# A change to a kernel

A Trainium2 kernel in raw Bass. Each change is traced through the code before it is run; then its result is given, and at the end why.

## The inputs

From the reference program:

~~~python
D_MODEL = 1024
BATCH = 1
SEQ = 256
DEPTH = 2
DEC_BATCH = 1
DEC_SEQ = 256
PAST_LEN = 128
HEAD_DIM = 64
N_Q_HEADS = 8
N_KV_HEADS = 2
Q_PER_KV = N_Q_HEADS // N_KV_HEADS
ATTN_WIDTH = N_Q_HEADS * HEAD_DIM
KV_WIDTH = N_KV_HEADS * HEAD_DIM
WINDOW = 128
ATTN_BLOCK = 128
KEY_SPAN = ATTN_BLOCK + 2 * WINDOW
ROPE_THETA = 10000.0
SSD_HEADS = 16
SSD_HEAD_DIM = 64
SSD_WIDTH = SSD_HEADS * SSD_HEAD_DIM
SSD_GROUPS = 2
SSD_HEADS_PER_GROUP = SSD_HEADS // SSD_GROUPS
SSD_STATE = 128
SSD_CONV = 5
SSD_CHUNK = 128
XBC_WIDTH = SSD_WIDTH + 2 * SSD_GROUPS * SSD_STATE
MIX_WIDTH = ATTN_WIDTH + SSD_WIDTH
IN_PROJ_WIDTH = ATTN_WIDTH + 2 * KV_WIDTH + SSD_WIDTH + XBC_WIDTH + 2 * SSD_HEADS
D_FF = 2816
FFN_CONV = 3
DEEPNORM_ALPHA = (2 * DEPTH) ** 0.25
DEEPNORM_BETA = (8 * DEPTH) ** -0.25
EPS = 1e-5
MASK_VALUE = -1e30
kernel_name = "hymba_style_bidir_ssd_swa_encoder"
_drawn_inputs = setup_inputs
def setup_inputs(seed: int = 0) -> dict:
    key = jax.random.key(seed)
    ks = jax.random.split(key, 24)
    f32 = jnp.float32
    nrm = lambda k, shape: jax.random.normal(k, shape, dtype=f32)
    dt0 = jnp.exp(jax.random.uniform(ks[9], (DEPTH, 2, SSD_HEADS), dtype=f32,
                                     minval=math.log(1e-3), maxval=math.log(1e-1)))
    return {
        "x_prompt": nrm(ks[0], (BATCH, SEQ, D_MODEL)),
        "x_sample": nrm(ks[1], (DEC_BATCH, DEC_SEQ, D_MODEL)),
        "ln_in_g": 1.0 + 0.02 * nrm(ks[2], (D_MODEL,)),
        "ln_in_b": 0.02 * nrm(ks[3], (D_MODEL,)),
        "w_in": nrm(ks[4], (DEPTH, D_MODEL, IN_PROJ_WIDTH)) * D_MODEL ** -0.5,
        "attn_sink": 0.5 * nrm(ks[5], (DEPTH, N_Q_HEADS)),
        "ssd_conv_w": nrm(ks[6], (DEPTH, SSD_CONV, XBC_WIDTH)) * SSD_CONV ** -0.5,
        "ssd_conv_b": 0.02 * nrm(ks[7], (DEPTH, XBC_WIDTH)),
        "ssd_a_log": jnp.log(jax.random.uniform(ks[8], (DEPTH, 2, SSD_HEADS), dtype=f32, minval=1.0, maxval=16.0)),
        "ssd_dt_bias": dt0 + jnp.log(-jnp.expm1(-dt0)),
        "ssd_d": 1.0 + 0.02 * nrm(ks[10], (DEPTH, SSD_HEADS)),
        "ssd_norm_g": 1.0 + 0.02 * nrm(ks[11], (DEPTH, SSD_WIDTH)),
        "w_out": nrm(ks[12], (DEPTH, MIX_WIDTH, D_MODEL)) * (MIX_WIDTH ** -0.5 * DEEPNORM_BETA),
        "ln1_g": 1.0 + 0.02 * nrm(ks[13], (DEPTH, D_MODEL)),
        "ln1_b": 0.02 * nrm(ks[14], (DEPTH, D_MODEL)),
        "w_up": nrm(ks[15], (DEPTH, D_MODEL, 2 * D_FF)) * D_MODEL ** -0.5,
        "ffn_conv_w": nrm(ks[16], (DEPTH, FFN_CONV, D_FF)) * FFN_CONV ** -0.5,
        "ffn_conv_b": 0.02 * nrm(ks[17], (DEPTH, D_FF)),
        "w_down": nrm(ks[18], (DEPTH, D_FF, D_MODEL)) * (D_FF ** -0.5 * DEEPNORM_BETA),
        "ln2_g": 1.0 + 0.02 * nrm(ks[19], (DEPTH, D_MODEL)),
        "ln2_b": 0.02 * nrm(ks[20], (DEPTH, D_MODEL)),
    }
def setup_inputs(seed=0):
    import zlib
    import numpy as np
    out = dict(_drawn_inputs(seed))
    spreads = {}
    factors = {'attn_sink': 8.0,
     'ssd_conv_b': 4.431,
     'ssd_d': 8.0,
     'ssd_norm_g': 6.741,
     'ffn_conv_b': 8.0}
    for name, (base, spread) in spreads.items():
        noise = np.random.default_rng([zlib.crc32(name.encode()), seed]).standard_normal(out[name].shape)
        drawn = base * np.exp(spread * noise) if base else spread * noise
        out[name] = __import__('jax').numpy.asarray(drawn.astype(out[name].dtype))
    for name, factor in factors.items():
        out[name] = (out[name] * factor).astype(out[name].dtype)
    return out
~~~

## The kernel

This version passes the check below. Parts that the changes do not touch are left out, as marked.

~~~python
from contextlib import ExitStack
import numpy as np
import concourse.bass as bass
from concourse import mybir
F32 = mybir.dt.float32
F32R = mybir.dt.float32r
ALU = mybir.AluOpType
ACT = mybir.ActivationFunctionType
AX_X = mybir.AxisListType.X
P = 128
DEPTH, D_MODEL, SEQ, NSEQ = 2, 1024, 256, 2
TOK = NSEQ * SEQ
BLK = 128
NBLK = TOK // BLK
HEAD = 64
QPK = 4
SSD_HEADS, SSD_WIDTH, STATE = 16, 1024, 128
HPG = 8
D_FF = 2816
CT = D_MODEL // P
FT = D_FF // P
ALPHA = (2 * DEPTH) ** 0.25
EPS = 1e-5
MASK = -1e30
SCALE = HEAD ** -0.5
U_DT = 0
U_K, U_V, U_Q = 1, 2, 3
U_CONV = 7
N_CONV = 12
U_Z = U_CONV + N_CONV
U_OUT = 27
N_OUT = 12
U_UP = U_OUT + N_OUT
U_DOWN = U_UP + 2 * FT
UNITS = U_DOWN + FT
RING = 5
AHEAD = RING - 1
LAST = 3
FINAL = 4
PM = {}
PF = {}
def _columns(table, widths):
    at = 0
    for name, w in widths:
        table[name] = (at, at + w)
        at += w
    return at
PM_W = _columns(PM, [("conv_w", N_CONV * 5), ("conv_b", N_CONV), ("norm_g", CT), ("sink", 8),
                     ("a_log", 32), ("dt_bias", 32), ("d_col", CT)])
PF_W = _columns(PF, [("conv_w", FT * 3), ("conv_b", FT), ("ln1_g", CT), ("ln1_b", CT),
                     ("ln2_g", CT), ("ln2_b", CT)])
CN = {}
CN_W = _columns(CN, [("ident", P), ("eps", 1), ("ln_g", CT), ("ln_b", CT), ("upper", P), ("lower", P), ("after", P),
                     ("before", P), ("cos", SEQ), ("sin", SEQ),
                     ("delta", HPG), ("neg_low", 1), ("is_a", 1), ("is_b", 1), ("a_of", 2), ("b_of", 2), ("cap", P), ("fold", 32)])
PAIRS = [(g, t) for g in range(2) for t in range(NBLK)]
PRODS = [(i, kind) for i in range(len(PAIRS)) for kind in ("fwd", "bwd", "off")]
CN_HEAD = CN["upper"][0]
ATTN = [(t, m) for t in range(NBLK) for m in range(2)]
A0 = 8
TOP = float(np.finfo(np.float32).max)
# ... lines 62 to 157 left out
SCHED = mixer_schedule()
FIRST_BANK = 2
PAIR_BANK = (2, 0, 4, 6)
TP_BANKS = ((2, 3, 0, 1), (4, 5, 6, 7))
NORMS = 2 * DEPTH + 1
def unit_bank(n):
    return FIRST_BANK + n if n < 2 else n % 2
def trunk(nc, x_in, units, pm_d, pf_d, cn_d, gb_d, h_d, y_d):
    ctx = ExitStack()
    with ctx:
        def sb(name, shape, dt=F32):
            return ctx.enter_context(nc.sbuf_tensor(name, shape, dt))
        def sem(name):
            return ctx.enter_context(nc.semaphore(name))
        STEP = 2048
        sb("to_step", [P, -(-nc.sbuf_base // STEP) * STEP - nc.sbuf_base], mybir.dt.uint8)
        raw = sb("raw", [P, RING, 1024])
        wlo = nc.alloc_sbuf_tensor_at("wlo", [P, RING, 1024], F32R, offset=nc.sbuf_base - RING * 4096)
        whi = sb("whi", [P, RING, 1024], F32R)
        hhi = sb("hhi", [P, CT, TOK], F32R)
        hlo = sb("hlo", [P, CT, TOK], F32R)
        KB = 1024
        ARENA_KB = 106
# ... lines 181 to 198 left out
        def at(name, kb, shape, dtype=F32, start=None):
            return nc.alloc_sbuf_tensor_at(name, shape, dtype, offset=(base if start is None else start) + int(kb * KB))
# ... lines 201 to 243 left out
        ps = ctx.enter_context(nc.psum_tensor("ps", [P, 8, 512], F32))
        def f(view):
            return view.bitcast(F32)
        def cst(name, lo=0, hi=None):
            a, b = CN[name]
            return cn[:, a + lo:(b if hi is None else a + hi)]
        def pmc(name, lo=0, hi=None):
            a, b = PM[name]
            return pm[:, a + lo:(b if hi is None else a + hi)]
# ... lines 253 to 257 left out
        unit_hi, unit_split, unit_used = sem("unit_hi"), sem("unit_split"), sem("unit_used")
# ... lines 259 to 278 left out
        rms_sq, rms_pair, rms_mm, rms_std = sem("rms_sq"), sem("rms_pair"), sem("rms_mm"), sem("rms_std")
        rms_high, rms_low = sem("rms_high"), sem("rms_low")
        ssd_normed, sh_done, sl_done = sem("ssd_normed"), sem("sh_done"), sem("sl_done")
        acc_done, ln_sum, ln_mu, ln_var = sem("acc_done"), sem("ln_sum"), sem("ln_mu"), sem("ln_var")
        ln_std, ln_rstd, ln_normed = sem("ln_std"), sem("ln_rstd"), sem("ln_normed")
        ln_table, ln_half = sem("ln_table"), sem("ln_half")
        tp_full, fm_even, fm_odd, ln_hi = sem("tp_full"), sem("fm_even"), sem("fm_odd"), sem("ln_hi")
        h_spilled, h_loaded, gb_loaded, affined = sem("h_spilled"), sem("h_loaded"), sem("gb_loaded"), sem("affined")
        y_scaled, y_ready = sem("y_scaled"), sem("y_ready")
        h_low, h_lows, entry_low = sem("h_low"), sem("h_lows"), sem("entry_low")
        entry_cols, entry_tp = sem("entry_cols"), sem("entry_tp")
        glu_center, glu_taps, glu_silu = sem("glu_center"), sem("glu_taps"), sem("glu_silu")
        glu_done, glu_hi, glu_ready = sem("glu_done"), sem("glu_hi"), sem("glu_ready")
        aux_use, y_use = {}, {}
        aux_free, y_free = [], []
        aux_counted, y_counted = {}, {}
        def take(use, free, counted, key, releases, counts=True):
            use[key] = len(free)
            free.append(releases)
            if counts:
                counted[key] = len(counted) + 1
# ... lines 300 to 325 left out
        AUX_N, Y_N = len(aux_counted), len(y_counted)
        def aux_bank(key):
            return 6 + aux_use[key] % 2
        def y_bank(key):
            return 4 + y_use[key] % 2
        def wait_aux_free(eng, L, key):
            n = aux_use[key] - 2
            if n >= 0:
                for s, per, count in aux_free[n]:
                    eng.wait_ge(s, L * per + count)
        def wait_y_free(eng, L, key):
            n = y_use[key] - 2
            if n >= 0:
                for s, per, count in y_free[n]:
                    eng.wait_ge(s, L * per + count)
        def wait_aux_full(eng, L, key):
            eng.wait_ge(aux_full, L * AUX_N + aux_counted[key])
        def wait_y_full(eng, L, key):
            eng.wait_ge(y_full, L * Y_N + y_counted[key])
        def unit(L, n):
            return L * UNITS + n
        def wait_high(eng, idx, s, j):
            eng.wait_ge(ln_hi, (idx * NSEQ + s) * 4 + j + 1)
        def wait_low(eng, idx, s, j):
            if idx == 0 and s == 0:
                eng.wait_ge(entry_low, j + 1)
            elif idx == 0:
                eng.wait_ge(h_low, j + 1)
            elif j < 2:
                eng.wait_ge(h_low, (idx * NSEQ + s) * 2 + j + 1)
            else:
                eng.wait_ge(h_lows, ((idx - 1) * NSEQ + s) * 2 + j - 1)
        def summed(idx, t):
            return idx * NBLK + max(idx - 1, 0) + t + 1 + (1 if idx and t == NBLK - 1 else 0)
        def transposed(s, c):
            return ps[:, TP_BANKS[s][c // 2], (c % 2) * SEQ:(c % 2 + 1) * SEQ]
        def pair_of(x, s, j):
            return x[:, 2 * j:2 * j + 2, token_cols(s)]
        def dt_raw(m):
            return raw[:, m % RING, 0:CT * 32].rearrange("p (c n) -> p c n", n=32)
        def dt_part(w, m, low):
            return w[:, m % RING, :].rearrange("p (c n) -> p c n", n=P)[:, :, 32 * low:32 * low + 32]
        def token_cols(s):
            return slice(s * SEQ, (s + 1) * SEQ)
        def norm_columns(idx):
            if idx == 0:
                return cst("ln_g"), cst("ln_b")
            which = "ln1" if idx % 2 else "ln2"
            (g0, g1), (b0, b1) = PF[which + "_g"], PF[which + "_b"]
            return pf[:, g0:g1], pf[:, b0:b1]
        block = ctx.enter_context(nc.Block())
        @block.sync
        def _(sp_eng):
            def load(m):
                if m >= RING:
                    sp_eng.wait_ge(unit_used, m - RING + 1)
                if m % UNITS == U_DT:
                    sp_eng.dma_start(raw[:, m % RING, 0:CT * 32], units[m][:, 0:CT * 32]).then_inc(raw_loaded[m % RING], 16)
                else:
                    sp_eng.dma_start(raw[:, m % RING, :], units[m]).then_inc(raw_loaded[m % RING], 16)
            def load_gb(idx):
                sp_eng.dma_start(gb[:], gb_d[idx].unsqueeze(0).broadcast_to((P, 2, D_MODEL))).then_inc(gb_loaded, 16)
            for t in range(2):
                sp_eng.dma_start(hb[:, t, :], x_in[t]).then_inc(x_loaded[t], 16)
            sp_eng.dma_start(cn[:, 0:CN_HEAD], cn_d[:, 0:CN_HEAD]).then_inc(cn_head, 16)
            load(0)
            load(1)
            for t in range(2, NBLK):
                sp_eng.dma_start(hb[:, t, :], x_in[t]).then_inc(x_loaded[t], 16)
            load(2)
            sp_eng.dma_start(cn[:, CN_HEAD:CN_W], cn_d[:, CN_HEAD:CN_W]).then_inc(cn_loaded, 16)
            for m in range(3, RING):
                load(m)
            for L in range(DEPTH):
                for n in range(UNITS):
                    if n == U_OUT + RING:
                        wait_aux_full(sp_eng, L, ("SD", 7))
                        load_gb(2 * L)
                        sp_eng.wait_ge(gated, L * 8 + 8)
                        sp_eng.wait_ge(seg_full, L * 16 + 16)
                        sp_eng.wait_ge(h_spilled, L * 16 + 16)
                        sp_eng.dma_start(ha[:], h_d).then_inc(h_loaded, 16)
                    if unit(L, n) >= RING:
                        load(unit(L, n))
                    if n == RING + 3:
                        sp_eng.wait_ge(ln_normed, L * 2 * NBLK + NBLK)
                        sp_eng.dma_start(h_d, hb[:]).then_inc(h_spilled, 16)
                    if n == U_DOWN + RING + 1:
                        wait_low(sp_eng, 2 * L + 1, 1, 1)
                        wait_low(sp_eng, 2 * L + 1, 1, 3)
                        load_gb(2 * L + 1)
            sp_eng.wait_ge(affined, (NORMS - 1) * 2 * NBLK)
            load_gb(NORMS - 1)
            for t in range(NBLK):
                for half in range(2):
                    cols = slice(half * 512, (half + 1) * 512)
                    sp_eng.wait_ge(y_ready, 2 * t + half + 1)
                    sp_eng.dma_start(y_d[t][:, cols], hb[:, t, cols]).then_inc(y_stored, 16)
            sp_eng.wait_ge(y_stored, NBLK * 2 * 16)
        @block.gpsimd
        def _(pool):
            def lows(idx):
                for s in range(NSEQ):
                    first = idx == 0 and s == 0
                    for j in () if idx == 0 and s else range(4) if first else (2, 3):
                        pool.wait_ge(ln_hi, (idx * NSEQ + s) * 4 + j + 1)
                        nc.gpsimd.tensor_tensor(pair_of(hlo, s, j), hfm[:, 2 * j:2 * j + 2, :], f(pair_of(hhi, s, j)),
                                                ALU.subtract).then_inc(entry_low if first else h_lows, 1)
            nc.gpsimd.memset(avg[:], 1.0 / D_MODEL).then_inc(avg_set, 1)
            for L in range(DEPTH):
                if L:
                    wait_low(pool, 2 * L, 1, 1)
                    wait_low(pool, 2 * L, 1, 3)
                else:
                    pool.wait_ge(x_loaded[1], 16)
                pool.dma_start(pm[:], pm_d[L]).then_inc(pm_loaded, 16)
                pool.dma_start(pf[:], pf_d[L]).then_inc(pf_loaded, 16)
                if L == 0:
                    lows(0)
                nc.gpsimd.memset(ln_dt[:, :, :, 1, :], 0.0).then_inc(ln_zeroed, 1)
                nc.gpsimd.memset(la_sides[:, 512:528], 0.0).then_inc(ln_zeroed, 1)
                nc.gpsimd.memset(f(off_w[:]), 0.0).then_inc(off_zeroed, 1)
                pool.wait_ge(pm_loaded, L * 16 + 16)
                for what, i in SCHED:
                    if what == "AN":
                        pool.wait_ge(as_den, L * 8 + i + 1)
                        for kt in range(2):
                            keys = sc[i % 2][:, :, kt * P:(kt + 1) * P]
                            nc.gpsimd.tensor_tensor(keys, keys, ast[:, i % 2, 5, :].unsqueeze(2).broadcast_to((P, QPK, P)),
                                                    ALU.mult).then_inc(as_norm, 1)
                    elif what == "XS":
                        if i == 8:
                            pool.wait_ge(cb_done, L * 8 + 8)
                        pool.wait_ge(silu_done, L * N_CONV + i + 1)
                        c = i - 4
                        nc.gpsimd.tensor_tensor(x_d[c // 4][:, c % 4, :], xsc[:, i % 2, :],
                                                pmc("d_col", c, c + 1).broadcast_to((P, TOK)), ALU.mult).then_inc(xd_done, 1)
                    elif what == "MV":
                        if i == 0:
                            pool.wait_ge(cum_done, L + 1)
                            pool.wait_ge(as_full, L * 8 + 8)
                        elif i == 2:
                            wait_y_full(pool, L, ("AP", 6, 1))
                        elif i == 3:
                            wait_aux_full(pool, L, ("AV", 3))
                        nc.gpsimd.tensor_tensor(heads[i][:],
                                                cum_a[:, i * P:(i + 1) * P].unsqueeze(1).broadcast_to((P, HPG, P)),
                                                cst("delta").unsqueeze(2).broadcast_to((P, HPG, P)),
                                                ALU.mult).then_inc(heads_done, 1)
                lows(2 * L + 1)
                if L < DEPTH - 1:
                    lows(2 * L + 2)
        @block.scalar
        def _(act):
            A = nc.scalar.activation
            def split(m):
                if m < DEPTH * UNITS:
                    act.wait_ge(raw_loaded[m % RING], (m // RING) * 16 + 16)
                    if m % UNITS == U_DT:
                        A(dt_part(whi, m, 0), dt_raw(m), ACT.Copy).then_inc(unit_hi, 1)
                    else:
                        A(whi[:, m % RING, :], raw[:, m % RING, :], ACT.Copy).then_inc(unit_hi, 1)
            def squares(idx, t):
                act.wait_ge(ln_mu, (idx - 1) * NBLK + t + 1)
                A(junk[:], hb[:, t, :], ACT.Square, bias=st[:, t, 1:2], accum_out=st[:, t, 2:3]).then_inc(ln_var, 1)
                act.wait_ge(ln_var, (idx - 1) * NBLK + t + 1)
                A(st[:, t, 3:4], st[:, t, 2:3], ACT.Sqrt, scale=1.0 / D_MODEL, bias=cst("eps")).then_inc(ln_std, 1)
            def root_first(t):
                act.wait_ge(ln_sum, t + 1)
                A(st[:, t, 3:4], st[:, t, 2:3], ACT.Sqrt, bias=cst("eps")).then_inc(ln_std, 1)
            def wide(idx, s, j):
                gam, bet = norm_columns(idx)
# ... lines 498 to 508 left out
            def high(idx, s, j):
                if j % 2:
                    act.wait_ge(fm_odd, (idx * NSEQ + s) * 4 + j + 1)
                else:
                    act.wait_ge(fm_even, (idx * NSEQ + s) * 4 + j + 2)
                A(pair_of(hhi, s, j), hfm[:, 2 * j:2 * j + 2, :], ACT.Copy).then_inc(ln_hi, 1)
            def highs(idx, s):
                wide(idx, s, 1)
                high(idx, s, 0)
                high(idx, s, 1)
                high(idx, s, 2)
                wide(idx, s, 3)
                high(idx, s, 3)
# ... lines 522 to 535 left out
            def root_table():
                A(spare[:], cst("eps"), ACT.Sqrt).then_inc(ln_table, 1)
# ... lines 538 to 550 left out
            act.wait_ge(avg_set, 1)
            A(avg_r[:], avg[:], ACT.Copy).then_inc(as_const, 1)
            A(big_i[:], ident, ACT.Copy, scale=MASK / SCALE).then_inc(as_const, 1)
            A(cut[:], cst("after"), ACT.Copy).then_inc(as_const, 1)
            for L in range(DEPTH):
                act.wait_ge(pm_loaded, L * 16 + 16)
                for what, i in SCHED:
                    if what in ("S", "SH"):
                        split(unit(L, i))
                    elif what == "E" and i == U_DT:
                        act.wait_ge(unit_used, L * UNITS + i + 1)
                        A(zt[0:64, :], ps[0:64, unit_bank(i), :], ACT.Copy).then_inc(dt_copied, 1)
                    elif what == "E" and U_CONV <= i < U_Z:
                        j = i - U_CONV
                        act.wait_ge(unit_used, L * UNITS + i + 1)
                        if j >= 2:
                            act.wait_ge(silu_done, L * N_CONV + j - 1)
# ... lines 568 to 571 left out
                    elif what == "E" and i < U_Z:
                        m = i - U_K
                        act.wait_ge(unit_used, L * UNITS + i + 1)
                        if i != U_V:
                            n = 0 if i == U_K else i - U_Q + 1
                            if n >= 2:
                                act.wait_ge(rope_done, L * 5 + n - 1)
                            for q in range(4):
                                A(ropet[n % 2][32 * q:32 * q + 32, :], ps[32 * (q ^ 1):32 * (q ^ 1) + 32, unit_bank(i), :],
                                  ACT.Copy).then_inc(rope_swapped, 1)
                        else:
                            wait_aux_full(act, L, ("DTT", 0))
                        dst = zt[:] if i == U_V else qk[:, 4 if i == U_K else i - U_Q, :]
                        A(dst, ps[:, unit_bank(i), :], ACT.Copy).then_inc(proj_copied, 1)
                    elif what == "E":
                        c = i - U_Z
                        act.wait_ge(unit_used, L * UNITS + i + 1)
                        if c >= 1:
                            act.wait_ge(zs_done, L * CT + c)
                        A(zt[:], ps[:, i % 2, :], ACT.Tanh, scale=0.5).then_inc(tanh_done, 1)
                    elif what == "SILU":
                        act.wait_ge(conv_taps, L * 4 * N_CONV + 4 * i + 4)
# ... lines 594 to 667 left out
                    elif what == "RN":
                        act.wait_ge(ssd_normed, L * CT + i + 1)
                        A(ahi[:, QPK + i, :], zs[:, i, :], ACT.Copy).then_inc(sh_done, 1)
                act.wait_ge(pf_loaded, L * 16 + 16)
                layer_norm(2 * L + 1, unit(L, U_UP))
                def glu(k):
# ... lines 674 to 685 left out
                    act.wait_ge(glu_done, L * FT + k + 1)
                    A(uhi[:, k, :], guf[:], ACT.Copy).then_inc(glu_hi, 1)
                for k in range(FT):
                    glu(k)
# ... lines 690 to 699 left out
        def _(pe):
            mm = nc.tensor.matmul
            def three(out, slot, cols, xhi, xlo, start, stop):
                mm(out, whi[:, slot, cols], xhi, start=start, stop=False)
                mm(out, whi[:, slot, cols], xlo, start=False, stop=False)
                return mm(out, wlo[:, slot, cols], xhi, start=False, stop=stop)
            def by_columns(slot, bank):
                for c in range(CT):
                    last = three(ps[:, bank, :], slot, slice(c * P, (c + 1) * P), hhi[:, c, :], hlo[:, c, :],
                                 c == 0, c == CT - 1)
                last.then_inc(unit_used, 1)
            def keep_warm(n, bank):
                for _ in range(n):
                    mm(ps[:, bank, 0:P], avg[:], avg[:], start=True, stop=True)
            def part(idx, used, n, s, kind, tiles):
                slot, bank = (used + n) % RING, (FIRST_BANK, FIRST_BANK + 1, 0)[n]
                for c in tiles:
                    x = (hlo if kind == "hi lo" else hhi)[:, c, token_cols(s)]
                    w = (wlo if kind == "lo hi" else whi)[:, slot, c * P:(c + 1) * P]
                    out = ps[:, bank, token_cols(s)]
                    if n == 0 and idx % 2 == 0:
                        out, w = ps[0:64, bank, token_cols(s)], whi[:, slot, c * P:c * P + 64]
                    stop = c == CT - 1 and kind == ("hi lo" if n == 0 and idx % 2 == 0 else "lo hi")
                    last = mm(out, w, x, start=c == 0 and kind == "hi hi", stop=stop, skip_group_check=True)
                    if s and stop:
                        last.then_inc(unit_used, 1)
            def entry_units():
                pe.wait_ge(unit_split, 1)
                for j in range(2):
                    wait_high(pe, 0, 0, j)
                    part(0, 0, 0, 0, "hi hi", (2 * j, 2 * j + 1))
                pe.wait_ge(unit_hi, 2)
                part(0, 0, 1, 0, "hi hi", range(4))
                for j in range(2):
# ... lines 734 to 742 left out
                transposes(0, 2)
                pe.wait_ge(unit_hi, 3)
                part(0, 0, 2, 0, "hi hi", range(CT))
                transposes(0, 3)
                part(0, 0, 2, 0, "hi lo", range(6))
                wait_low(pe, 0, 0, 3)
                for n in range(3):
                    part(0, 0, n, 0, "hi lo", (6, 7))
                pe.wait_ge(unit_split, 2)
                part(0, 0, 1, 0, "lo hi", range(CT))
                for j in range(2):
# ... lines 754 to 760 left out
                part(0, 0, 1, 1, "lo hi", range(4))
                pe.wait_ge(unit_split, 3)
                part(0, 0, 2, 0, "lo hi", range(CT))
                second_half(0, 0)
            def second_half(idx, used):
                for kind in ("hi hi", "hi lo", "lo hi"):
                    part(idx, used, 2, 1, kind, range(4))
# ... lines 768 to 771 left out
                wait_low(pe, idx, 1, 3)
                part(idx, used, 0, 1, "hi lo", range(4, CT))
                if idx % 2:
                    part(idx, used, 0, 1, "lo hi", range(4, CT))
                for n in (1, 2):
                    for kind in ("hi hi", "hi lo", "lo hi"):
                        part(idx, used, n, 1, kind, range(4, CT))
            def first_units(idx, used):
                split_units = range(idx % 2 == 0, 2)
                pe.wait_ge(unit_split, used + 1)
                for j in range(2):
                    wait_low(pe, idx, 0, j)
                    for kind in ("hi hi", "hi lo"):
                        part(idx, used, 0, 0, kind, (2 * j, 2 * j + 1))
                pe.wait_ge(unit_split, used + 2)
                for kind in ("hi hi", "hi lo"):
                    part(idx, used, 1, 0, kind, range(4))
                for n in split_units:
                    part(idx, used, n, 0, "lo hi", range(4))
                transposes(idx, 2)
                for j in (2, 3):
                    wait_low(pe, idx, 0, j)
                    for n in range(2):
                        for kind in ("hi hi", "hi lo"):
                            part(idx, used, n, 0, kind, (2 * j, 2 * j + 1))
                for n in split_units:
                    part(idx, used, n, 0, "lo hi", range(4, CT))
                transposes(idx, 3)
                pe.wait_ge(unit_split, used + 3)
                for kind in ("hi hi", "hi lo", "lo hi"):
                    part(idx, used, 2, 0, kind, range(CT))
                for j in range(2):
                    wait_low(pe, idx, 1, j)
                    for n in range(2):
                        for kind in ("hi hi", "hi lo"):
                            part(idx, used, n, 1, kind, (2 * j, 2 * j + 1))
                for n in split_units:
                    part(idx, used, n, 1, "lo hi", range(4))
                second_half(idx, used)
            def transposes(idx, t):
                s = t // 2
                pe.wait_ge(ln_normed, idx * NBLK + t + 1)
                pe.wait_ge(ln_sum, summed(idx, 2 * s + 1))
                for c in range(CT):
                    last = nc.tensor.transpose(transposed(s, c)[:, (t % 2) * BLK:(t % 2 + 1) * BLK],
                                               hb[:, t, c * P:(c + 1) * P], ident)
                last.then_inc(tp_full, 1)
            def three_rows(bank, slot, xhi, xlo, start, stop):
                t, half = divmod(bank, 2)
                rows, cols = slice(t * BLK, (t + 1) * BLK), slice(half * 512, (half + 1) * 512)
                mm(ps[:, bank, :], xhi[:, rows], whi[:, slot, cols], start=start, stop=False)
                mm(ps[:, bank, :], xlo[:, rows], whi[:, slot, cols], start=False, stop=False)
                return mm(ps[:, bank, :], xhi[:, rows], wlo[:, slot, cols], start=False, stop=stop)
            def by_rows(slot, xhi, xlo, start=False, before=None, banks=range(8), ends=True):
                for b in banks:
                    if before and b in before:
                        pe.wait_ge(*before[b])
                    last = three_rows(b, slot, xhi, xlo, start, False)
                if ends:
                    last.then_inc(unit_used, 1)
            def last_units(idx, units3):
                for t in range(NBLK):
                    if t == NBLK - 1:
                        transposes(idx, 1)
                        for half in range(2):
                            for j, (slot, xhi, xlo) in enumerate(units3):
                                last = three_rows(2 * t + half, slot, xhi, xlo, False, j == LAST - 1)
                                if half:
                                    last.then_inc(unit_used, 1)
                            if half == 0:
                                last.then_inc(acc_done, 1)
                        continue
                    for j, (slot, xhi, xlo) in enumerate(units3):
                        for half in range(2):
                            last = three_rows(2 * t + half, slot, xhi, xlo, False, j == LAST - 1)
                        if t == NBLK - 2 and j == LAST - 2:
                            transposes(idx, 0)
                    last.then_inc(acc_done, 1)
            def final_units(units4, used):
                for t in range(NBLK):
                    for half in range(2):
                        for j, (slot, xhi, xlo) in enumerate(units4):
                            if t == 0 and half == 0:
                                pe.wait_ge(unit_split, used + j + 1)
                            last = three_rows(2 * t + half, slot, xhi, xlo, False, j == FINAL - 1)
                        if half or t == NBLK - 1:
                            last.then_inc(acc_done, 1)
            pe.wait_ge(avg_set, 1)
            keep_warm(18, 7)
            pe.wait_ge(cn_head, 16)
            for half in range(2):
                for t in range(2):
                    pe.wait_ge(ln_normed, 2 if t and half else 1)
                    if t and not half:
                        pe.wait_ge(entry_cols, 1)
# ... lines 867 to 873 left out
            for L in range(DEPTH):
                for what, i in SCHED:
# ... lines 876 to 882 left out
                    elif what == "G" and i < U_OUT:
                        if i < 4:
                            pass
                        elif U_CONV <= i - 2 < U_Z:
                            pe.wait_ge(conv_taps, L * 4 * N_CONV + 4 * (i - 2 - U_CONV) + 4)
                        elif U_K <= i - 2 < U_CONV:
                            pe.wait_ge(proj_copied, L * 6 + i - 2 - U_K + 1)
                        elif i - 2 >= U_Z:
                            pe.wait_ge(zs_done, L * CT + i - 2 - U_Z + 1)
                        pe.wait_ge(unit_split, L * UNITS + i + 1)
                        by_columns(unit(L, i) % RING, unit_bank(i))
                    elif what == "G":
                        k = i - U_OUT
                        pe.wait_ge(unit_split, L * UNITS + i + 1)
                        before = None
                        rms_bank = aux_bank(("RS", 0))
                        if k == 0:
                            pe.wait_ge(y_sum, L * 8 + 8)
                            before = {rms_bank: (rms_std, L + 1)}
                        if k >= QPK:
                            pe.wait_ge(sl_done, L * CT + k - QPK + 1)
                        by_rows(unit(L, i) % RING, ahi[:, k, :], alo[:, k, :], k == 0, before,
                                (13 - rms_bank, rms_bank) if k < 3 else range(8))
                    elif what == "GT":
                        pe.wait_ge(unit_split, unit(L, U_UP))
                        pe.wait_ge(sl_done, L * CT + CT)
                        last_units(2 * L + 1, [(unit(L, U_OUT + k) % RING, ahi[:, k, :], alo[:, k, :])
                                               for k in range(N_OUT - LAST, N_OUT)])
                    elif what == "GA":
                        u, banks = i
                        pe.wait_ge(unit_split, L * UNITS + u + 1)
                        if u == U_OUT and 2 in banks:
                            pe.wait_ge(exp_done, L * 24 + 23)
                        else:
                            pe.wait_ge(exp_done, L * 24 + 24)
                            pe.wait_ge(zs_done, L * CT + CT)
                        pe.wait_ge(al_done, L * 4 + 4)
                        by_rows(unit(L, u) % RING, ahi[:, u - U_OUT, :], alo[:, u - U_OUT, :], u == U_OUT, banks=banks, ends=False)
                    elif what == "DTT":
                        pe.wait_ge(dt_copied, L + 1)
# ... lines 923 to 1061 left out
                        mm(ps[:, aux_bank((what, i)), :], avg_r[:], rms_hi[:], start=True, stop=False)
                        pe.wait_ge(rms_low, L + 1)
                        mm(ps[:, aux_bank((what, i)), :], avg_r[:], rms_lo[:], start=False, stop=True).then_inc(rms_mm, 1)
                first_units(2 * L + 1, unit(L, U_UP))
                for k in range(1, FT):
                    if k >= 4:
                        pe.wait_ge(glu_done, L * FT + k - 3)
                    for half in range(1 if k == 1 else 0, 2):
                        n = U_UP + 2 * k + half
                        pe.wait_ge(unit_split, unit(L, n) + 1)
                        by_columns(unit(L, n) % RING, PAIR_BANK[k % 4] + half)
                count = LAST if L < DEPTH - 1 else FINAL
                for k in range(FT - count):
                    pe.wait_ge(unit_split, unit(L, U_DOWN + k) + 1)
                    pe.wait_ge(glu_ready, L * FT + k + 1)
                    banks, before = range(8), None
                    if k == 0:
                        banks, before = [], {}
                        for p in range(FT - 4, FT):
                            b = PAIR_BANK[p % 4]
                            banks += [b, b + 1]
                            before[b] = (glu_done, L * FT + p + 1)
                    by_rows(unit(L, U_DOWN + k) % RING, uhi[:, k, :], ulo[:, k, :], k == 0, before, banks)
                if L < DEPTH - 1:
                    pe.wait_ge(unit_split, unit(L, UNITS))
                pe.wait_ge(glu_ready, L * FT + FT)
                downs = [(unit(L, U_DOWN + k) % RING, uhi[:, k, :], ulo[:, k, :]) for k in range(FT - count, FT)]
                if L < DEPTH - 1:
                    last_units(2 * L + 2, downs)
                else:
                    final_units(downs, unit(L, UNITS - FINAL))
        @block.vector
        def _(dve):
            V = nc.vector
            def split(m):
                if m < DEPTH * UNITS:
                    dve.wait_ge(unit_hi, m + 1)
                    if m % UNITS == U_DT:
                        V.tensor_tensor(dt_part(whi, m, 1), dt_raw(m), f(dt_part(whi, m, 0)),
                                        ALU.subtract).then_inc(unit_split, 1)
                        return
                    V.tensor_tensor(wlo[:, m % RING, :], raw[:, m % RING, :], f(whi[:, m % RING, :]),
                                    ALU.subtract).then_inc(unit_split, 1)
            def gain(idx, h, i):
                t, row = i % NBLK, i // NBLK
                if i == 0:
                    dve.wait_ge(gb_loaded, idx * 16 + 16)
                if row:
                    dve.wait_ge(affined, idx * 2 * NBLK + t + 1)
                V.tensor_tensor(h[:, t, :], h[:, t, :], gb[:, row, :], ALU.add if row else ALU.mult).then_inc(affined, 1)
            def sums(idx, t):
                dve.wait_ge(acc_done, (idx - 1) * NBLK + t + 1)
                dve.wait_ge(affined, (idx - 1) * 2 * NBLK + NBLK + t + 1)
                h = ha if idx % 2 else hb
                V.scalar_tensor_tensor(out=hb[:, t, :].rearrange("p (b n) -> p b n", b=2),
                                       in0=h[:, t, :].rearrange("p (b n) -> p b n", b=2), scalar=ALPHA,
                                       in1=ps[:, 2 * t:2 * t + 2, :], op0=ALU.mult, op1=ALU.add,
                                       accum_out=st[:, t, 0:1]).then_inc(ln_sum, 1)
                dve.wait_ge(ln_sum, summed(idx, t))
                V.tensor_scalar(st[:, t, 1:2], st[:, t, 0:1], -1.0 / D_MODEL, None, ALU.mult).then_inc(ln_mu, 1)
# ... lines 1122 to 1137 left out
            def moments(t):
                for half in range(2):
                    dve.wait_ge(x_loaded[t], 16)
                    V.bn_stats(moms[:, t, half, :], hb[:, t, half * 512:(half + 1) * 512]).then_inc(ln_half, 1)
                dve.wait_ge(ln_half, 2 * t + 2)
                V.bn_aggr(st[:, t, 1:3], moms[:, t, :, :]).then_inc(ln_sum, 1)
            def normed_first(t):
                rstd(0, t)
                dve.wait_ge(ln_rstd, t + 1)
                if t == 1:
                    for half in range(2):
                        x = hb[:, t, half * 512:(half + 1) * 512]
                        V.tensor_scalar(x, x, st[:, t, 1:2], st[:, t, 3:4], ALU.subtract, ALU.mult).then_inc(
                            ln_normed if half else entry_cols, 1)
                else:
                    V.tensor_scalar(hb[:, t, :], hb[:, t, :], st[:, t, 1:2], st[:, t, 3:4], ALU.subtract,
                                    ALU.mult).then_inc(ln_normed, 1)
            def rstd(idx, t):
                dve.wait_ge(ln_std, idx * NBLK + t + 1)
                V.reciprocal(st[:, t, 3:4], st[:, t, 3:4]).then_inc(ln_rstd, 1)
            def normed(idx, t):
                rstd(idx, t)
                dve.wait_ge(ln_rstd, idx * NBLK + t + 1)
                V.tensor_scalar(hb[:, t, :], hb[:, t, :], st[:, t, 1:2], st[:, t, 3:4], ALU.add, ALU.mult).then_inc(ln_normed, 1)
            def affine(idx, s, j):
                gam, bet = norm_columns(idx)
# ... lines 1164 to 1171 left out
                for c in (2 * j, 2 * j + 1):
                    V.tensor_scalar(hfm[:, c, :], transposed(s, c), gam[:, c:c + 1], bet[:, c:c + 1],
                                    ALU.mult, ALU.add).then_inc(fm_even, 1)
            def low(idx, s, j):
                dve.wait_ge(ln_hi, (idx * NSEQ + s) * 4 + j + 1)
                V.tensor_tensor(pair_of(hlo, s, j), hfm[:, 2 * j:2 * j + 2, :], f(pair_of(hhi, s, j)),
                                ALU.subtract).then_inc(h_low, 1)
# ... lines 1179 to 1220 left out
            def chain(ins):
                count[0] += 1
                ins.then_inc(link, 1)
                dve.wait_ge(link, count[0])
            for L in range(DEPTH):
                dve.wait_ge(pm_loaded, L * 16 + 16)
                for what, i in SCHED:
# ... lines 1228 to 1257 left out
                    elif what == "SX":
                        X, AB = sp[:, 0, :], sp[:, 1, :]
# ... lines 1260 to 1289 left out
                    elif what == "SP2":
                        X, E_ = sp[:, 0, :], sp[:, 2, :]
# ... lines 1292 to 1379 left out
                        chain(V.scalar_tensor_tensor(out=other, in0=cst("after" if t % 2 else "before").unsqueeze(1).broadcast_to((P, QPK, P)),
                                                     scalar=MASK / SCALE, in1=other, op0=ALU.mult, op1=ALU.add))
# ... lines 1382 to 1496 left out
    def by_columns(w):
        n = w.shape[1] // P
        return w.reshape(CT, P, n, P).transpose(2, 1, 0, 3).reshape(n, P, D_MODEL)
    def channels(v):
        return v.reshape(-1, P).T
    def everywhere(v):
        return np.broadcast_to(v.reshape(1, -1), (P, v.size))
# ... lines 1504 to 1510 left out
    units, pms, pfs = [], [], []
# ... lines 1512 to 1542 left out
def kernel(**inputs):
# ... lines 1544 to 1547 left out
    for name, a in lay_out(**{k: np.asarray(v) for k, v in inputs.items()}).items():
        a = np.ascontiguousarray(a)
        arrays[f"in_{name}"] = a
        args.append(nc.dram_tensor(f"in_{name}", a.shape, mybir.dt.from_np(a.dtype), kind="ExternalInput").ap())
    h_d = nc.dram_tensor("h_kept", (P, NBLK, D_MODEL), F32, kind="Internal").ap()
    y_d = nc.dram_tensor("out_y", (NBLK, P, D_MODEL), F32, kind="ExternalOutput").ap()
# ... lines 1554 to 1558 left out
~~~

## The check

Each version is built for the chip and then run in the instruction-level simulator with its race detector on. The run must end, and the outputs must be finite and agree with the reference within bounds. A version can fail by a data race, a semaphore race, a deadlock, NaN or inf, wrong values, a read of memory that it has not written, or a refusal by the build. The simulator fills memory that was never written with NaN and refuses most reads of bytes that still belong to an earlier tile.

## Change 1, to the kernel above

~~~diff
--- before.py
+++ after.py
@@ -285,6 +285,8 @@
         tp_full, fm_even, fm_odd, ln_hi = sem("tp_full"), sem("fm_even"), sem("fm_odd"), sem("ln_hi")
         h_spilled, h_loaded, gb_loaded, affined = sem("h_spilled"), sem("h_loaded"), sem("gb_loaded"), sem("affined")
         y_scaled, y_ready = sem("y_scaled"), sem("y_ready")
+        low_minus = sem("low_minus")
+        low_added = [sem(f"low_added{k}") for k in range(RING)]
         h_low, h_lows, entry_low = sem("h_low"), sem("h_lows"), sem("entry_low")
         entry_cols, entry_tp = sem("entry_cols"), sem("entry_tp")
         glu_center, glu_taps, glu_silu = sem("glu_center"), sem("glu_taps"), sem("glu_silu")
@@ -344,6 +346,17 @@
             eng.wait_ge(y_full, L * Y_N + y_counted[key])
         def unit(L, n):
             return L * UNITS + n
+        def by_dma(m):
+            return m % UNITS >= U_DOWN
+        def splits(m):
+            return sum(not by_dma(n) for n in range(m))
+        def adds(m):
+            return sum(by_dma(n) for n in range(m))
+        def wait_split(eng, m):
+            if by_dma(m):
+                eng.wait_ge(low_added[m % RING], 16 * sum(by_dma(n) and n % RING == m % RING for n in range(m + 1)))
+            else:
+                eng.wait_ge(unit_split, splits(m + 1))
         def wait_high(eng, idx, s, j):
             eng.wait_ge(ln_hi, (idx * NSEQ + s) * 4 + j + 1)
         def wait_low(eng, idx, s, j):
@@ -473,6 +486,10 @@
                                                 cst("delta").unsqueeze(2).broadcast_to((P, HPG, P)),
                                                 ALU.mult).then_inc(heads_done, 1)
                 lows(2 * L + 1)
+                for n in range(U_DOWN, UNITS):
+                    m = unit(L, n)
+                    pool.wait_ge(low_minus, adds(m + 1))
+                    pool.dma_start(wlo[:, m % RING, :], units[m], accum_op=ALU.add).then_inc(low_added[m % RING], 16)
                 if L < DEPTH - 1:
                     lows(2 * L + 2)
         @block.scalar
@@ -485,6 +502,9 @@
                         A(dt_part(whi, m, 0), dt_raw(m), ACT.Copy).then_inc(unit_hi, 1)
                     else:
                         A(whi[:, m % RING, :], raw[:, m % RING, :], ACT.Copy).then_inc(unit_hi, 1)
+                    if by_dma(m):
+                        act.wait_ge(unit_hi, m + 1)
+                        A(wlo[:, m % RING, :], f(whi[:, m % RING, :]), ACT.Copy, scale=-1.0).then_inc(low_minus, 1)
             def squares(idx, t):
                 act.wait_ge(ln_mu, (idx - 1) * NBLK + t + 1)
                 A(junk[:], hb[:, t, :], ACT.Square, bias=st[:, t, 1:2], accum_out=st[:, t, 2:3]).then_inc(ln_var, 1)
@@ -778,12 +798,12 @@
                         part(idx, used, n, 1, kind, range(4, CT))
             def first_units(idx, used):
                 split_units = range(idx % 2 == 0, 2)
-                pe.wait_ge(unit_split, used + 1)
+                wait_split(pe, used)
                 for j in range(2):
                     wait_low(pe, idx, 0, j)
                     for kind in ("hi hi", "hi lo"):
                         part(idx, used, 0, 0, kind, (2 * j, 2 * j + 1))
-                pe.wait_ge(unit_split, used + 2)
+                wait_split(pe, used + 1)
                 for kind in ("hi hi", "hi lo"):
                     part(idx, used, 1, 0, kind, range(4))
                 for n in split_units:
@@ -797,7 +817,7 @@
                 for n in split_units:
                     part(idx, used, n, 0, "lo hi", range(4, CT))
                 transposes(idx, 3)
-                pe.wait_ge(unit_split, used + 3)
+                wait_split(pe, used + 2)
                 for kind in ("hi hi", "hi lo", "lo hi"):
                     part(idx, used, 2, 0, kind, range(CT))
                 for j in range(2):
@@ -852,7 +872,7 @@
                     for half in range(2):
                         for j, (slot, xhi, xlo) in enumerate(units4):
                             if t == 0 and half == 0:
-                                pe.wait_ge(unit_split, used + j + 1)
+                                wait_split(pe, used + j)
                             last = three_rows(2 * t + half, slot, xhi, xlo, False, j == FINAL - 1)
                         if half or t == NBLK - 1:
                             last.then_inc(acc_done, 1)
@@ -889,11 +909,11 @@
                             pe.wait_ge(proj_copied, L * 6 + i - 2 - U_K + 1)
                         elif i - 2 >= U_Z:
                             pe.wait_ge(zs_done, L * CT + i - 2 - U_Z + 1)
-                        pe.wait_ge(unit_split, L * UNITS + i + 1)
+                        wait_split(pe, unit(L, i))
                         by_columns(unit(L, i) % RING, unit_bank(i))
                     elif what == "G":
                         k = i - U_OUT
-                        pe.wait_ge(unit_split, L * UNITS + i + 1)
+                        wait_split(pe, unit(L, i))
                         before = None
                         rms_bank = aux_bank(("RS", 0))
                         if k == 0:
@@ -904,13 +924,13 @@
                         by_rows(unit(L, i) % RING, ahi[:, k, :], alo[:, k, :], k == 0, before,
                                 (13 - rms_bank, rms_bank) if k < 3 else range(8))
                     elif what == "GT":
-                        pe.wait_ge(unit_split, unit(L, U_UP))
+                        wait_split(pe, unit(L, U_UP) - 1)
                         pe.wait_ge(sl_done, L * CT + CT)
                         last_units(2 * L + 1, [(unit(L, U_OUT + k) % RING, ahi[:, k, :], alo[:, k, :])
                                                for k in range(N_OUT - LAST, N_OUT)])
                     elif what == "GA":
                         u, banks = i
-                        pe.wait_ge(unit_split, L * UNITS + u + 1)
+                        wait_split(pe, unit(L, u))
                         if u == U_OUT and 2 in banks:
                             pe.wait_ge(exp_done, L * 24 + 23)
                         else:
@@ -1068,11 +1088,11 @@
                         pe.wait_ge(glu_done, L * FT + k - 3)
                     for half in range(1 if k == 1 else 0, 2):
                         n = U_UP + 2 * k + half
-                        pe.wait_ge(unit_split, unit(L, n) + 1)
+                        wait_split(pe, unit(L, n))
                         by_columns(unit(L, n) % RING, PAIR_BANK[k % 4] + half)
                 count = LAST if L < DEPTH - 1 else FINAL
                 for k in range(FT - count):
-                    pe.wait_ge(unit_split, unit(L, U_DOWN + k) + 1)
+                    wait_split(pe, unit(L, U_DOWN + k))
                     pe.wait_ge(glu_ready, L * FT + k + 1)
                     banks, before = range(8), None
                     if k == 0:
@@ -1083,7 +1103,8 @@
                             before[b] = (glu_done, L * FT + p + 1)
                     by_rows(unit(L, U_DOWN + k) % RING, uhi[:, k, :], ulo[:, k, :], k == 0, before, banks)
                 if L < DEPTH - 1:
-                    pe.wait_ge(unit_split, unit(L, UNITS))
+                    for n in range(UNITS - LAST, UNITS):
+                        wait_split(pe, unit(L, n))
                 pe.wait_ge(glu_ready, L * FT + FT)
                 downs = [(unit(L, U_DOWN + k) % RING, uhi[:, k, :], ulo[:, k, :]) for k in range(FT - count, FT)]
                 if L < DEPTH - 1:
@@ -1094,7 +1115,7 @@
         def _(dve):
             V = nc.vector
             def split(m):
-                if m < DEPTH * UNITS:
+                if m < DEPTH * UNITS and not by_dma(m):
                     dve.wait_ge(unit_hi, m + 1)
                     if m % UNITS == U_DT:
                         V.tensor_tensor(dt_part(whi, m, 1), dt_raw(m), f(dt_part(whi, m, 0)),
~~~

### Trace

1. The hunks in order.
- Semaphores `low_minus` and five `low_added{k}` are added.
- `by_dma`, `splits`, `adds` and `wait_split` are added as host arithmetic over unit numbers.
- Pool: after `lows(2 * L + 1)`, 22 accumulating DMAs per layer into `wlo[:, m % RING, :]`.
- ScalarE `split`: for a by-DMA unit, a second ACTIVATE writes `wlo` as minus `whi`.
- PE: waits on `unit_split` become `wait_split` in `first_units`, `final_units`, both "G" branches, "GT", "GA", the up loop, the down loop and the wait before the last three down units.
- DVE `split` skips by-DMA units.

2. Unit numbers. `U_UP` = 27 + 12 = 39, `U_DOWN` = 39 + 44 = 83, `UNITS` = 83 + 22 = 105. By-DMA units are 83..104 and 188..209. The total is 210. RING 5 divides 105, so unit 105 is in slot 0.

3. Where does `wlo` lie? `raw` takes RING * 4096 bytes per partition and ends at `nc.sbuf_base`. `wlo` is placed at `offset=nc.sbuf_base - RING * 4096`, exactly on `raw`. So the old DVE subtract ran in place. Does the new ACTIVATE destroy bytes of `raw` that are still wanted? The only reader of `raw` for such a unit is now the copy to `whi`. `act.wait_ge(unit_hi, m + 1)` holds the second ACTIVATE until that copy is complete. `unit_hi` is incremented once per unit in order, so m + 1 means precisely this copy. The DMA takes its source from `units[m]` in DRAM, not from `raw`. The alias is harmless, and the same wait covers the read of `whi`.

4. Could the slot's previous owner still be in use when ScalarE overwrites it? Take m = 83, slot 3. ScalarE waits for `raw_loaded[3]` at (83 // 5) * 16 + 16 = 272. Sync issued that load after `unit_used` reached 79, which means that units 0..78 are finished on PE. Unit 78 was the earlier owner. For m = 88 the load waits for 84 uses, so unit 83's matmuls are complete. Those waited for `low_added[3]`, so unit 83's accumulation had landed before the load overwrote the same bytes. The chain is closed by `sp_eng.wait_ge(unit_used, m - RING + 1)`.

5. Semaphore values of `low_minus`. For m = 83 the pool waits for `adds(84)` = 1, for 84 it waits for 2, for 104 for 22; in layer 1 unit 188 waits for 23 and 209 for 44. ScalarE alone increments it by 1, in unit order. The values match.

6. Semaphore values of `low_added`. Unit 83 is the first in slot 3: 16. Units 88, 93, 98 and 103 give 32, 48, 64, 80. Unit 188 (188 % 5 = 3) gives 96. Slot 0 starts with 85 at 16, and 104 is in slot 4: 84, 89, 94, 99, 104 give 80. Can two DMAs in flight share one of these semaphores, the mixing of completion counts that the Trainium skill's DMA page warns about? Two DMAs of one slot are five units apart. The later one needs `low_minus` of m, thus a reloaded slot, thus `unit_used` past m - 5, thus the full 16 of the earlier. Never two in flight, so a multiple of 16 identifies a complete transfer.

7. `unit_split` values after the skip. DVE no longer increments for 22 units a layer. In layer 1, unit 105 waits for `splits(106)` = 84; unit 144 for `splits(145)` = 123; unit 187 for 166. DVE has done 83 splits in layer 0, so unit 105 is its 84th. In layer 0, any unit below 83 gives m + 1 as before, so the unchanged `pe.wait_ge(unit_hi, 2)` and `unit_split` 1, 2, 3 in `entry_units` stay right. "GT" asks for `unit(L, U_UP) - 1`: 38 gives 39, and 143 gives 122, which are splits through the last out unit. Lines 876 to 882 are left out; whether they hold a further wait cannot be told.

8. Does each user of a by-DMA unit wait for its own semaphore? For k < 22 - count the down loop calls `wait_split` per unit. For layer 0 the three last units 102, 103, 104 are in slots 2, 3, 4, and the new loop waits for each. This loop does not rely on the order in which the DMAs complete. In layer 1 `used` is unit(1, 101) = 206, and j = 0..3 waits for 206..209 at t = 0, half = 0, each before its first matmul. Later t values follow on the same in-order queue. No unit goes unwaited.

9. DVE reuse of a slot in the next layer. Unit 105 goes to slot 0, last used by 100. DVE waits for `unit_hi` 106, which follows `raw_loaded[0]`, which follows `unit_used` 101, which follows PE's wait for the DMA of 100. DVE's write for unit 105, which goes into `whi`, is ordered after the accumulate.

10. Is there a cycle through the pool queue? The pool first finishes `lows(1)`, needing `ln_hi` from the layer norm before the FFN. Up units need no pool DMA. It then waits for `low_minus` 1..22. Minus of unit 104 needs unit 99 used. That needs DMAs 83..99, already issued in order, and `glu_ready`, which the printed part does not tie to a later pool instruction. Only then does it reach `lows(2)`, whose results are for the next norm's units. ScalarE's split of 104 comes before that of 105 by unit order, and does not need those lows. In layer 1 nothing follows the loop. No cycle appears in the printed lines; `glu` and `layer_norm` are partly left out.

11. What went with the DVE split? It lost `dve.wait_ge(unit_hi, m + 1)` for down units. That wait could have ordered other DVE work behind ScalarE incidentally, for example in the glu. The printed glu handoffs have their own semaphores: `glu_done`, `glu_hi`, `glu_ready`. The DVE glu lines are left out, so nothing more can be shown.

12. Operand legality. The ACTIVATE reads and writes SBUF with an immediate scale, which is legal. The DMA is issued from Pool with accumulate; the Trainium skill's "DMA: Bandwidth & Descriptors" allows accumulation and casts on the software path only, and says that a float32r destination casts. Both are asked for here, on the right queue. The skill does not say that the two exclude each other. Each row is 1024 elements, under the 2048 element CCE limit. Each destination element is named once, and nothing else touches the slot between `low_minus` and `low_added`, as its accumulation warning demands.

13. Is the value right? `whi` is the float32r rounding of w, so minus `whi` survives the float32r write exactly. The DMA adds w: w - `whi`, the same number the DVE formed. If the cast were applied to w before the add, the result would be zero and the low part lost; the skill does not state that order. A sum followed by a cast gives the earlier `wlo`. This remains the real uncertainty.

14. Space: six semaphores, no SBUF. `wlo` bytes exist before the accumulate reads them, written by the new ACTIVATE.

15. Weighing. The riskiest new access is the accumulate into memory shared by `raw` and `wlo`. It is closed in front by `pool.wait_ge(low_minus, adds(m + 1))` and behind by `wait_split` with `unit_used`. No count is off and no cycle was found. What remains is a possible refusal or an early rounding of the casting accumulate, and unseen glu ordering. The forecast is that it passes.

Verdict before the run: it passes the check (chance of passing: 73 in 100).

### Result

The version passed the check.

## Why change 1 passed

A near version read memory that it had not written, or went out of bounds:

~~~text
RuntimeError: Attempt to read data for sbuf tensor wlo_49 (id: 8) accessed memory that's potentially conflicting with
  - raw (line 169, 
~~~

From that version to this one:

~~~diff
--- before.py
+++ after.py
@@ -490,5 +490,5 @@
                     m = unit(L, n)
                     pool.wait_ge(low_minus, adds(m + 1))
-                    pool.dma_start(raw[:, m % RING, :], units[m], accum_op=ALU.add).then_inc(low_added[m % RING], 16)
+                    pool.dma_start(wlo[:, m % RING, :], units[m], accum_op=ALU.add).then_inc(low_added[m % RING], 16)
                 if L < DEPTH - 1:
                     lows(2 * L + 2)
@@ -505,5 +505,5 @@
                     if by_dma(m):
                         act.wait_ge(unit_hi, m + 1)
-                        A(raw[:, m % RING, :], f(whi[:, m % RING, :]), ACT.Copy, scale=-1.0).then_inc(low_minus, 1)
+                        A(wlo[:, m % RING, :], f(whi[:, m % RING, :]), ACT.Copy, scale=-1.0).then_inc(low_minus, 1)
             def squares(idx, t):
                 act.wait_ge(ln_mu, (idx - 1) * NBLK + t + 1)
~~~

The easiest break is the name under which the low part is written. `raw` and `wlo` share the same bytes: `wlo` is placed at `offset=nc.sbuf_base - RING * 4096`, right after `raw` is allocated. The load puts unit m there as `raw`, and PE reads the low part as `wlo[:, slot, cols]`.

`A(wlo[:, m % RING, :], f(whi[:, m % RING, :]), ACT.Copy, scale=-1.0)` rewrites the whole slot under the name `wlo`. The accumulating DMA then reads and writes it under that name. In the base kernel the DVE subtract into `wlo` did this; it still does for the other units except `U_DT`, whose low part goes into `whi`.

The near version differs only in that both writers name `raw`. Its message refuses a read of `wlo_49` over memory that conflicts with `raw`. The message names no reading instruction; it is likely a PE matmul with `wlo` in `three_rows`. The rule comes from the check and the message, not from a skill page.

The order is kept by `act.wait_ge(unit_hi, m + 1)`, by `pool.wait_ge(low_minus, adds(m + 1))`, and by `wait_split` with one `low_added` per slot. The last agrees with the skill's DMA page: wait for the full 16, with one semaphore per buffer in flight.

The trace in hindsight. The forecast was right. Steps 3, 4, 6, 8 and 14 decided it. Step 3 found the alias but weighed only lost bytes; step 14 named the new ACTIVATE as writer of `wlo`, without saying that after a write as `raw` the read as `wlo` would be refused.

Recounted and correct: 272, 79, 80, 96, 84, 123, 166, 39, 122, and units 206 to 209. 

Steps 7, 10 and 11 touched left-out lines, and the split order of 104 before 105 in step 10 rests partly on them. The pass settles, for the checker, that there is no deadlock or race there and that the build takes the casting accumulate with values within bounds. It does not settle the order of cast and add on a chip (not run).

To carry over. When a split moves to other engines over two tensors that share bytes, check that each new writer, an accumulating DMA included, names the tensor the later reader names, as well as that the accesses are ordered by full completion counts.
